# A change to a kernel

A Trainium2 kernel in Tile. Each change is traced through the code before it is run; then its result is given, and at the end why.

## The inputs

From the reference program:

~~~python
D_MODEL = 1024
BATCH = 1
SEQ = 1024
DEPTH = 2
LRU_WIDTH = D_MODEL
LRU_BLOCKS = 8
LRU_BLOCK = LRU_WIDTH // LRU_BLOCKS
CONV_WIDTH = 4
LRU_C = 8.0
HEAD_DIM = 64
N_Q_HEADS = D_MODEL // HEAD_DIM
N_KV_HEADS = 2
GQA_GROUP = N_Q_HEADS // N_KV_HEADS
ATTN_WIDTH = N_Q_HEADS * HEAD_DIM
KV_WIDTH = N_KV_HEADS * HEAD_DIM
WINDOW = 128
REL_BUCKETS = 32
REL_MAX_DIST = 128
CHUNK = 128
GMLP_WIDTH = 2 * D_MODEL
GMLP_GROUPS = 8
GMLP_GROUP_DIM = GMLP_WIDTH // GMLP_GROUPS
EPS = 1e-6
N_EVEN = (DEPTH + 1) // 2
N_ODD = DEPTH // 2
IN_A_SPLITS = (LRU_WIDTH, LRU_WIDTH, ATTN_WIDTH, KV_WIDTH, KV_WIDTH, ATTN_WIDTH)
IN_A_WIDTH = sum(IN_A_SPLITS)
OUT_A_WIDTH = LRU_WIDTH + ATTN_WIDTH
IN_C_WIDTH = 3 * GMLP_WIDTH
kernel_name = "hybrid_rglru_swa_sink_chunked_gmlp"
~~~

The reference program's inputs, by name, type and shape:

~~~text
x: float32 [1, 1024, 1024]
norm_a: float32 [1, 1024]
w_in_a: float32 [1, 1024, 4352]
conv_w: float32 [1, 4, 1024]
conv_b: float32 [1, 1024]
gate_a_w: float32 [1, 8, 128, 128]
gate_a_b: float32 [1, 1024]
gate_x_w: float32 [1, 8, 128, 128]
gate_x_b: float32 [1, 1024]
lru_lambda: float32 [1, 1024]
q_norm_g: float32 [1, 64]
k_norm_g: float32 [1, 64]
sinks: float32 [1, 16]
w_out_a: float32 [1, 2048, 1024]
rel_bias: float32 [32, 16]
norm_c: float32 [1, 1024]
w_in_c: float32 [1, 1024, 6144]
ln_v_g: float32 [1, 2048]
ln_v_b: float32 [1, 2048]
spatial_w: float32 [1, 8, 128, 128]
spatial_b: float32 [1, 8, 128]
w_out_c: float32 [1, 2048, 1024]
~~~

## The kernel

This version passes the check below. Parts that the changes do not touch are left out, as marked.

~~~python
import math
from contextlib import ExitStack
import numpy as np
import concourse.bass as bass
import concourse.tile as tile
from concourse import mybir
from concourse.masks import make_identity
from concourse._compat import with_exitstack
F32 = mybir.dt.float32
F32R = mybir.dt.float32r
AF = mybir.ActivationFunctionType
ALU = mybir.AluOpType
AX = mybir.AxisListType
ET = mybir.EngineType
P = 128
S = 1024
D = 1024
NT = S // P
KT = D // P
HD = 64
NH = 16
NKV = 2
EPS = 1e-6
SPLIT_STEPS = {(c, b): i + 4 * c for c in range(3) for b, i in ((2, 7), (3, 8), (4, 9), (6, 10))}
SPLIT_STEPS.update({(3, 1): 19, (3, 2): 20, (3, 3): 21, (3, 6): 22})
NEG = -1.0e30
C_ZA, C_GA, C_Q, C_K, C_V, C_GB = 0, 1024, 2048, 3072, 3200, 3328
W_IN_A = 4352
GW = 2048
NDIST = 383
R_CONV_W, R_CONV_B, R_GAB, R_GXB, R_LAM, R_LNG, R_LNB = 0, 32, 40, 48, 56, 64, 80
N_ROWS = 96
def bc(ap, pos, n):
    dims = [list(d) for d in ap.ap]
    dims.insert(pos, [0, n])
    return bass.AP(tensor=ap.tensor, offset=ap.offset, ap=dims)
def flip(ap):
    dims = [list(d) for d in ap.ap]
    step, n = dims[-1]
    dims[-1] = [-step, n]
    return bass.AP(tensor=ap.tensor, offset=ap.offset + step * (n - 1), ap=dims)
def rows_bc(ap, n):
    return bass.AP(tensor=ap.tensor, offset=ap.offset, ap=[[0, P], [1, n]])
# ... lines 44 to 48 left out
):
# ... lines 50 to 53 left out
    const = ctx.enter_context(tc.tile_pool(name="const", bufs=1))
    big = ctx.enter_context(tc.tile_pool(name="big", bufs=16))
    wpool = ctx.enter_context(tc.tile_pool(name="wpool", bufs=5))
    rawpool = ctx.enter_context(tc.tile_pool(name="rawpool", bufs=2))
    ps = ctx.enter_context(tc.tile_pool(name="ps", bufs=8, space=bass.MemoryType.PSUM))
    dram = ctx.enter_context(tc.tile_pool(name="dram", bufs=1, space=bass.MemoryType.DRAM))
    def bank(name):
        return ps.tile([P, 512], F32, tag="p", name=name)
    def big_tile(dt, name):
        return big.tile([P, 2048], dt, tag="m", name=name)
    specs = []
    index = {}
    def add_spec(key, src):
        index[key] = len(specs)
        specs.append(src)
    def cols_k4(w, kh, c0):
        return w[kh * 512:(kh + 1) * 512, c0:c0 + 256].rearrange("(k p) c -> p k c", p=P)
    def cols_k8(w, c0):
        return w[:, c0:c0 + P].rearrange("(k p) c -> p k c", p=P)
    def cols_k2(w, r0, c0):
        return w[r0:r0 + 256, c0:c0 + 512].rearrange("(k p) c -> p k c", p=P)
# ... lines 75 to 90 left out
    def fetch_weights(i):
        for j in range(len(raws), min(i, last_spec[0]) + 1):
            raws[j] = rawpool.tile([P, specs[j].shape[1], specs[j].shape[2]], F32, tag="raw", name=f"raw{j}")
            nc.sync.dma_start(out=raws[j], in_=specs[j])
    def load_weights(i, prefetch=True):
        for j in range(len(wtiles), min(i, last_spec[0]) + 1):
            fetch_weights(j)
            hi = wpool.tile(list(raws[j].shape), F32R, tag="wh", name=f"wh{j}")
            lo = wpool.tile(list(raws[j].shape), F32R, tag="wl", name=f"wl{j}")
            nc.scalar.copy(out=hi, in_=raws[j])
            nc.vector.tensor_tensor(out=lo, in0=raws[j], in1=hi.bitcast(F32), op=ALU.subtract)
            wtiles.append((hi, lo))
            if prefetch:
                fetch_weights(j + 2)
    def weight(*key):
        i = index[key]
        load_weights(i + ahead[0])
        return wtiles[i]
    def mm3(acc, lh, ll, rh, rl, first, last, shared=False):
        nc.tensor.matmul(acc, lhsT=lh, rhs=rh, start=first, stop=False, skip_group_check=shared)
        nc.tensor.matmul(acc, lhsT=lh, rhs=rl, start=False, stop=False, skip_group_check=shared)
        nc.tensor.matmul(acc, lhsT=ll, rhs=rh, start=False, stop=last, skip_group_check=shared)
    ident = const.tile([P, P], F32, name="ident")
    make_identity(nc, ident)
    half_neg = const.tile([P, 8], F32, name="half_neg")
    nc.vector.memset(half_neg, -0.5)
    pair_ones = const.tile([P, 2], F32, name="pair_ones")
# ... lines 118 to 120 left out
    def power_rsqrt(dst, mean, width, name):
        m = small.tile([P, width], F32, tag="rsq", name=name)
        nc.vector.tensor_scalar(out=m, in0=mean[0], scalar1=mean[1], scalar2=EPS, op0=ALU.mult, op1=ALU.add)
        nc.gpsimd.tensor_tensor(out=dst, in0=m, in1=half_neg[:, :width], op=ALU.pow)
    small = ctx.enter_context(tc.tile_pool(name="small", bufs=4))
    def norm_square(xt, t, pool):
        xs = pool.tile([P, D], F32, tag="x4k", name=f"nxs{t}", bufs=3)
        ss = small.tile([P, 1], F32, tag="nss", name=f"nss{t}")
        nc.scalar.activation(out=xs, in_=xt, func=AF.Square, accum_out=ss)
        return xs, ss
    def norm_root(ss, t):
        rs = small.tile([P, 1], F32, tag="nrs", name=f"nrs{t}")
        power_rsqrt(rs, (ss, 1.0 / D), 1, f"nm{t}")
        return rs
    def norm_rs(xt, t, pool):
        xs, ss = norm_square(xt, t, pool)
        return xs, norm_root(ss, t)
    def norm_mul(xt, xs, rs, gain, parts=1):
        n = D // parts
        for i in range(parts):
            sl = slice(i * n, (i + 1) * n)
            nc.vector.scalar_tensor_tensor(out=xs[:, sl], in0=xt[:, sl], scalar=rs, in1=gain[:, sl],
                                           op0=ALU.mult, op1=ALU.mult)
    def h_tiles(tag):
        return [[[big_tile(F32R, f"{tag}{part}{i}{j}").rearrange("p (k s) -> p k s", k=4) for j in range(2)]
                 for i in range(2)] for part in "hl"]
    def h_at(hs, k, s0, n):
        return hs[k // 4][s0 // 512][:, k % 4, s0 % 512:s0 % 512 + n]
    def norm_transpose(xs, name, hh, hl, t):
        for i in range(2):
            pt = bank(f"pt{name}_{i}")
            for k in range(4):
                nc.tensor.transpose(pt[:, k * P:(k + 1) * P], xs[:, (4 * i + k) * P:(4 * i + k + 1) * P], ident)
            src = pt.rearrange("p (k s) -> p k s", k=4)
            c0 = (t % 4) * P
            dst_h = hh[i][t // 4][:, :, c0:c0 + P]
            dst_l = hl[i][t // 4][:, :, c0:c0 + P]
            nc.scalar.copy(out=dst_h, in_=src)
            nc.vector.tensor_tensor(out=dst_l, in0=src, in1=dst_h.bitcast(F32), op=ALU.subtract)
            yield src
    def proj_stationary_w(acc, key, hh, hl, s0, k0=0, k1=8):
        wh, wl = weight(*key)
        for k in range(k0, k1):
            mm3(acc, wh[:, k, :], wl[:, k, :], h_at(hh, k, s0, 512), h_at(hl, k, s0, 512),
                k == 0, k == 7)
    hh, hl = h_tiles("h")
    cols = const.tile([P, N_ROWS], F32, name="cols")
    sink_bc = const.tile([P, NH], F32, name="sink_bc")
    gk2 = const.tile([P, HD], F32, name="gk2")
    c_full = const.tile([P, 8], F32, name="c_full")
    c_half = const.tile([P, 8], F32, name="c_half")
    rdram = dram.tile([NH, 384], F32, name="rdram")
    x1dram = dram.tile([S, D], F32, name="x1dram")
    vdram = dram.tile([8, P, NT, 256], F32, name="vdram")
    ydram = dram.tile([8, P, 2, S], F32, name="ydram")
    p0 = ExitStack()
    pre = p0.enter_context(tc.tile_pool(name="pre", bufs=1, reuse_waits="tile"))
    xps = {}
    def load_x(t):
        if t % 2 == 0:
            xps[t // 2] = big_tile(F32, f"xp{t // 2}").rearrange("p (t c) -> p t c", t=2)
        xt = xps[t // 2][:, t % 2, :]
        nc.sync.dma_start(out=xt, in_=x[t * P:(t + 1) * P, :])
        return xt
    manual = tc.manual_schedule(engines={ET.Activation, ET.DVE, ET.Pool, ET.SP})
    manual.__enter__()
    xts = [load_x(0), load_x(1)]
    gain_a = pre.tile([P, D], F32, name="gain_a")
# ... lines 189 to 191 left out
    gq_bc = pre.tile([P, HD], F32, name="gq_bc")
    gk_bc = pre.tile([P, HD], F32, name="gk_bc")
# ... lines 194 to 199 left out
    kv_rows = pre.tile([P, NT, 256], F32, name="kv_rows")
    def kv_pass(t, w_part, h_part, first, last):
        if first:
            kst[t] = bank(f"pk{t}")
        hs = (hh, hl)[h_part]
        for kh in range(2):
            w = weight("kv", kh)[w_part]
            for k in range(4):
                kk = kh * 4 + k
                nc.tensor.matmul(kst[t][:, :256], lhsT=h_at(hs, kk, t * P, P), rhs=w[:, k, :],
                                 start=first and kk == 0, stop=last and kk == 7)
    def kv_raw(t):
        kraw = kv_rows[:, t, :]
        nc.scalar.copy(out=kraw, in_=kst[t][:, :256])
        sq = pre.tile([P, P], F32, tag="ksq", name=f"ksq{t}", bufs=2)
        nc.vector.tensor_tensor(out=sq, in0=kraw[:, :P], in1=kraw[:, :P], op=ALU.mult)
        ss = small.tile([P, 2], F32, tag="kss", name=f"kss{t}")
        nc.vector.tensor_reduce(out=ss, in_=sq.rearrange("p (h d) -> p h d", d=HD), axis=AX.X, op=ALU.add)
        rs = small.tile([P, 2], F32, tag="krs", name=f"krs{t}")
        power_rsqrt(rs, (ss, 1.0 / HD), 2, f"km{t}")
        kst[t] = kraw, rs
    def v_split():
        v = kv_rows[:, :, P:2 * P].rearrange("p b (h d) -> p b h d", d=HD)
        more = pre.tile([P, NT - 1, NKV, HD], F32, name="v_diff")
        nc.scalar.copy(out=v_all[:, :, :, 0, :], in_=v)
        nc.gpsimd.tensor_tensor(out=more, in0=v[:, :NT - 1], in1=v[:, 1:], op=ALU.subtract)
        nc.gpsimd.tensor_tensor(out=v_all[:, :, :, 1, :], in0=v, in1=v_all[:, :, :, 0, :].bitcast(F32), op=ALU.subtract)
        nc.scalar.copy(out=v_more[:, 1:, :, 0, :], in_=more)
        nc.gpsimd.tensor_tensor(out=v_more[:, 1:, :, 1, :], in0=more, in1=v_more[:, 1:, :, 0, :].bitcast(F32),
                                op=ALU.subtract)
    def k_norm(t):
        kraw, rs = kst[t]
        kn = pre.tile([P, 2, HD], F32, tag="kn", name=f"kn{t}", bufs=2)
        for h in range(2):
            nc.vector.scalar_tensor_tensor(out=kn[:, h, :], in0=kraw[:, h * HD:(h + 1) * HD],
                                           scalar=rs[:, h:h + 1], in1=gk2, op0=ALU.mult, op1=ALU.mult)
        ks_h = pre.tile([P, 2, 2, HD], F32R, tag="ks_h", name=f"ks_h{t}", bufs=2)
        ks_l = pre.tile([P, 2, 2, HD], F32R, tag="ks_l", name=f"ks_l{t}", bufs=2)
        nc.scalar.copy(out=ks_h, in_=bc(kn, 2, 2))
        nc.gpsimd.tensor_tensor(out=ks_l, in0=bc(kn, 2, 2), in1=ks_h.bitcast(F32), op=ALU.subtract)
        kst[t] = ks_h, ks_l
    def k_transpose(t, ks_h, ks_l):
        pt = bank(f"pkt{t}")
        for h in range(2):
            for r, ks in enumerate((ks_h, ks_l)):
                nc.tensor.transpose(pt[:, (2 * h + r) * P:(2 * h + r + 1) * P],
                                    ks[:, h].bitcast(F32).rearrange("p r d -> p (r d)"), ident)
        for h in range(2):
            nc.scalar.copy(out=kt[h][:, :, t * P:(t + 1) * P],
                           in_=pt[:, h * 256:(h + 1) * 256].rearrange("p (r s) -> p r s", r=2))
    def col(r0, n):
        return cols[:, r0 + n:r0 + n + 1]
    rel_ext = pre.tile([33, NH], F32, name="rel_ext")
    oh = pre.tile([33, NDIST + 1], F32, name="oh")
    rows = pre.tile([N_ROWS, P], F32, name="rows")
    nc.vector.memset(rel_ext, NEG)
    def load_consts():
        nc.sync.dma_start(out=sink_bc, in_=rows_bc(sinks[0], NH))
        nc.sync.dma_start(out=rel_ext[0:32, :], in_=rel_bias)
        nc.sync.dma_start(out=oh, in_=onehot)
        for r0, src in ((R_CONV_B, conv_b), (R_GAB, gate_a_b), (R_GXB, gate_x_b), (R_LAM, lru_lambda)):
            nc.sync.dma_start(out=rows[r0:r0 + 8, :], in_=src[0].rearrange("(k p) -> k p", p=P))
        for r0, src in ((R_LNG, ln_v_g), (R_LNB, ln_v_b)):
            nc.sync.dma_start(out=rows[r0:r0 + 16, :], in_=src[0].rearrange("(k p) -> k p", p=P))
        nc.sync.dma_start(out=rows[R_CONV_W:R_CONV_W + 32, :],
                          in_=conv_w[0].rearrange("w (k p) -> (w k) p", p=P))
    def tail_consts():
        pb = bank("pb")
        nc.tensor.matmul(pb[:NH, :NDIST + 1], lhsT=rel_ext, rhs=oh, start=True, stop=True)
        rsb = pre.tile([NH, NDIST + 1], F32, name="rsb")
        nc.vector.tensor_copy(out=rsb, in_=pb[:NH, :NDIST + 1])
        nc.sync.dma_start(out=rdram, in_=rsb)
        pr = bank("pr")
        nc.tensor.transpose(pr[:, :N_ROWS], rows, ident[:N_ROWS, :N_ROWS])
        nc.vector.tensor_copy(out=cols, in_=pr[:, :N_ROWS])
    gb_acc = {}
    yb = [None] * 4
    def gb_step(c, f, half, khalf):
        if yb[c] is None:
            yb[c] = big_tile(F32, f"yb{c}").rearrange("p (f s) -> p f s", f=2)
        if khalf == 0:
            gb_acc[0] = bank(f"gb{c}_{f}_{half}")
        acc = gb_acc[0]
        proj_stationary_w(acc, ("gb", 2 * c + f), hh, hl, half * 512, khalf * 4, khalf * 4 + 4)
        return (yb[c][:, f, half * 512:(half + 1) * 512], acc) if khalf == 1 else None
    def gb_silu(c):
        nc.scalar.activation(out=yb[c], in_=yb[c], func=AF.Silu)
    def gb_part(c, f, half):
        for kh in range(2):
            evac = gb_step(c, f, half, kh)
        nc.scalar.copy(out=evac[0], in_=evac[1])
    def decay_consts():
        lam = cols[:, R_LAM:R_LAM + 8]
        sp = [const.tile([P, 8], F32, name=f"sp{i}") for i in range(5)]
# ... lines 294 to 311 left out
    def norm_next(t):
        if t < NT:
            xsr[t] = norm_rs(xts[t], t, pre)
    def mul_next(t):
        if t < NT:
            norm_mul(xts[t], *xsr[t], gain_a, parts=2 if t < 2 else 1)
    def transpose_next(t):
        if t < NT:
            list(norm_transpose(xsr[t][0], t, hh, hl, t))
# ... lines 321 to 336 left out
    for t in range(NT):
# ... lines 338 to 341 left out
        else:
# ... lines 343 to 347 left out
            k_norm(t - 1)
            if t == 2 or t == 3:
                load_weights(t)
            kv_pass(t, 0, 1, False, True)
        if t == 3:
            tail_consts()
        if t == 3 or t == 4:
            gb_part(0, t - 3, 0)
        if t >= 2:
# ... lines 357 to 365 left out
    decay_consts()
    manual.__exit__(None, None, None)
    p0.close()
    p1 = ExitStack()
    at = p1.enter_context(tc.tile_pool(name="at", bufs=2, reuse_waits="tile"))
# ... lines 371 to 373 left out
    def bias_tile(hp):
        if hp not in bias_tiles:
            bt = at.tile([P, 2, 256], F32, tag="bias", name=f"bias{hp}")
            src = bass.AP(tensor=rdram.tensor, offset=rdram.offset + hp * 2 * 384,
                          ap=[[1, P], [384, 2], [1, 256]])
            nc.sync.dma_start(out=bt, in_=src)
            bias_tiles[hp] = bt
        return bias_tiles[hp]
    q_state = {}
    def q_step(hc, j):
        c, half = divmod(hc, 2)
        p, kh = divmod(j, 2)
        if kh == 0:
            q_state["acc"] = bank(f"pq{hc}_{p}")
        proj_stationary_w(q_state["acc"], ("q", c, p), hh, hl, half * 512, kh * 4, kh * 4 + 4)
        return kh == 1
    def q_parts(hc, p):
        acc = q_state["acc"]
        if p == 0:
            q_state[hc] = at.tile([P, 4, 4, P], F32R, tag="qs", name=f"qs{hc}"), []
        qs = q_state[hc][0]
        def block(p0):
            return flip(acc[p0:p0 + HD, :].rearrange("p (b s) -> p b s", b=4))
        sq = at.tile([P, 4, P], F32, tag="sq", name=f"sq{hc}_{p}", bufs=1)
# ... lines 398 to 404 left out
    def q_stats(hc, p, sq):
        acc = bank(f"st{hc}_{p}")
        for b in range(4):
            nc.tensor.matmul(acc[:, 2 * b:2 * b + 2], lhsT=sq[:, b, :], rhs=pair_ones, start=True, stop=True)
        m = small.tile([P, 8], F32, tag="qm", name=f"qm{hc}_{p}", bufs=2)
        rs = small.tile([P, 8], F32, tag="qrs", name=f"qrs{hc}_{p}", bufs=5)
        rms = small.tile([P, 8], F32, tag="qrms", name=f"qrms{hc}_{p}", bufs=5)
        nc.vector.tensor_scalar(out=m, in0=acc[:, :8], scalar1=1.0 / HD, scalar2=EPS, op0=ALU.mult, op1=ALU.add)
        nc.gpsimd.tensor_tensor(out=rs, in0=m, in1=half_neg, op=ALU.pow)
        nc.gpsimd.tensor_tensor(out=rms, in0=m, in1=rs, op=ALU.mult)
        q_state[hc][1].append((rs, rms))
    def att_bias(u):
        c, b = units[u]
        k0 = 0 if b else P
        e = at.tile([P, 4, 256], F32, tag="e", name=f"e{u}", bufs=3)
# ... lines 420 to 429 left out
    def att_s(u):
# ... lines 431 to 437 left out
        mx = small.tile([P, 4], F32, tag="mx", name=f"mx{u}")
        nm = small.tile([P, 4], F32, tag="nm", name=f"nm{u}")
        sums = small.tile([P, 4], F32, tag="sums", name=f"sums{u}")
# ... lines 441 to 457 left out
        es = small.tile([P, 4], F32, tag="es", name=f"es{u}")
        nc.vector.tensor_tensor(out=es, in0=sink_bc[:, 4 * c:4 * c + 4], in1=nm, op=ALU.add)
        st["nm"], st["sums"], st["es"] = nm, sums, es
    def att_exp(u):
        st = state[u]
        e = st["e"][:, :, st["k0"]:256]
        nc.scalar.activation(out=st["es"], in_=st["es"], func=AF.Exp)
        for h in range(4):
            nc.scalar.activation(out=e[:, h], in_=e[:, h], func=AF.Exp,
                                 bias=st["nm"][:, h:h + 1], accum_out=st["sums"][:, h:h + 1])
    def att_add(u):
        e, st = state[u]["e"], state[u]
        p = st["p"] = e[:, :, 0:P] if units[u][1] else e[:, :, P:256]
        if units[u][1]:
            nc.gpsimd.tensor_tensor(out=p, in0=p, in1=e[:, :, P:256], op=ALU.add)
    def att_scale(u):
        st = state[u]
        p = st["p"]
        den = small.tile([P, 4], F32, tag="den", name=f"den{u}")
        nc.vector.tensor_tensor(out=den, in0=st["sums"], in1=st["es"], op=ALU.add)
        nc.vector.reciprocal(out=den, in_=den)
        nc.vector.tensor_tensor(out=p, in0=p, in1=bc(den, 2, P), op=ALU.mult)
    def att_pt(u):
# ... lines 481 to 485 left out
        ph, pl = [at.tile([P, 2, 2, P], F32R, tag=f"p{r}", name=f"p{r}{u}", bufs=1) for r in "hl"]
# ... lines 487 to 490 left out
        if units[u][1]:
            for r, part in zip("hl", st["parts"]):
                m = at.tile([P, 512], F32R, tag=f"m{r}", name=f"m{r}{u}", bufs=1)
# ... lines 494 to 496 left out
    def att_pv(u):
        c, b = units[u]
        st = state[u]
        acc = bank(f"pv{u}")
        terms = [(v_all, part) for part in st["parts"]] + [(v_more, part) for part in st["before"]]
        for n, (v, part) in enumerate(terms):
            nc.tensor.matmul(acc, lhsT=v[:, b, c // 2].rearrange("p r d -> p (r d)"), rhs=part, start=n == 0,
                             stop=n == len(terms) - 1)
        ot = at.tile([P, 256], F32, tag="ot", name=f"ot{u}", bufs=1)
        nc.scalar.copy(out=ot[0:HD, :], in_=acc[HD:P, 0:256])
        nc.scalar.copy(out=ot[HD:P, :], in_=acc[0:HD, 256:512])
        st["acc"], st["ot"] = acc, ot
    def att_out(u):
        c, b = units[u]
        acc, ot = state[u]["acc"], state[u]["ot"]
        nc.vector.tensor_tensor(out=ot[0:HD, :], in0=acc[0:HD, 0:256], in1=ot[0:HD, :], op=ALU.add)
        nc.vector.tensor_tensor(out=ot[HD:P, :], in0=acc[HD:P, 256:512], in1=ot[HD:P, :], op=ALU.add)
        y = yb[c][:, :, b * P:(b + 1) * P]
        nc.gpsimd.tensor_tensor(out=y, in0=flip(ot.rearrange("p (j s) -> p j s", j=2)), in1=y, op=ALU.mult)
        state[u] = None
    za0 = [None]
    mix_acc = {}
    def mix_a_part(n, kind, half, khalf):
        if khalf == 0:
            mix_acc[n, kind, half] = bank(f"{kind}{n}_{half}")
        proj_stationary_w(mix_acc[n, kind, half], (kind, n), hh, hl, half * 512, khalf * 4, khalf * 4 + 4)
    def mix_a_product(n, kind):
        for half in range(2):
            for kh in range(2):
                mix_a_part(n, kind, half, kh)
    def mix_a_first(b):
        if b == 0:
            za0[0] = big_tile(F32, "za0").rearrange("p (i s) -> p i s", i=2)
        i, half, kh = b // 4, (b // 2) % 2, b % 2
        mix_a_part(0, ("za", "ga")[i], half, kh)
        return (za0[0][:, i, half * 512:(half + 1) * 512], mix_acc[0, ("za", "ga")[i], half]) if kh else None
    NU = len(units)
    manual = tc.manual_schedule(engines={ET.Activation, ET.DVE, ET.Pool})
    manual.__enter__()
    for j in range(2):
        q_step(0, j)
# ... lines 538 to 548 left out
    for t in range(NU + 2):
# ... lines 550 to 583 left out
        if t >= 2:
            att_out(t - 2)
    manual.__exit__(None, None, None)
    p1.close()
    const_c = ctx.enter_context(tc.tile_pool(name="const_c", bufs=1))
    def load_x1(src, tiles):
        for i in range(len(tiles), len(tiles) + 2):
            xt = big_tile(F32, "x1").rearrange("p (t c) -> p t c", t=2)
            nc.sync.dma_start(out=xt, in_=src[i * 256:(i + 1) * 256, :].rearrange("(t p) c -> p t c", p=P))
            tiles.append(xt)
    def split_a(hi, lo, src):
        hi, lo = [part.rearrange("p (k s) -> p k s", k=2) for part in (hi, lo)]
        nc.scalar.copy(out=hi, in_=src)
        nc.vector.tensor_tensor(out=lo, in0=src, in1=hi.bitcast(F32), op=ALU.subtract)
        return hi, lo
    def split_b(src, name):
        hi = wpool.tile([P, 2, 512], F32R, tag="wh", name=f"wh_{name}")
        lo = wpool.tile([P, 2, 512], F32R, tag="wl", name=f"wl_{name}")
        nc.scalar.copy(out=hi, in_=src)
        nc.vector.tensor_tensor(out=lo, in0=src, in1=hi.bitcast(F32), op=ALU.subtract)
        return hi, lo
    def load_quarter(alloc, w, r0, nh):
        ts = []
        for j in range(2):
            ts.append(alloc(j))
            nc.sync.dma_start(out=ts[j], in_=cols_k2(w, r0 + 256 * j, nh * 512))
        return ts
    def raw_quarter(w, r0, nh, name):
        return load_quarter(lambda j: rawpool.tile([P, 2, 512], F32, tag="raw", name=f"{name}{j}"), w, r0, nh)
    def winograd(acc_tiles, pool_of, w, parts, b11, first_a, done, after, finish):
# ... lines 614 to 619 left out
        t = [b11[0], None]
        b = {}
        xs = {}
        loaded = [0]
        def load_b(s):
            while loaded[0] <= min(s, len(turns) - 1):
                i, n = turns[loaded[0]]
                for name in needs[i]:
                    kh, nh = int(name[1]) - 1, int(name[2]) - 1
                    b[n, name] = load_quarter(
                        lambda j: pool_of().tile([P, 2, 512], F32, tag="braw", name=f"{name}_{i}{n}_{j}", bufs=4),
                        w, parts[n][0] + kh * 512, nh)
                if (i, n) == (1, 0):
                    t[1] = load_quarter(lambda j: pool_of().tile([P, 2, 512], F32, tag="t1", name=f"b11_{j}", bufs=2),
                                        w, parts[1][0], 0)
                loaded[0] += 1
        def combine(eng, dst, p, q, op):
            for j in range(2):
                eng.tensor_tensor(out=dst[j], in0=p[j], in1=q[j], op=op)
        def quarter(n, kh, h):
            return [parts[n][1](2 * kh + j)[:, :, h * 512:(h + 1) * 512] for j in range(2)]
        def sums_a(n, i):
            a11, a21, a12, a22 = [quarter(n, kh, h) for kh in range(2) for h in range(2)]
            if i == 1:
                xs[n] = [pool_of().tile([P, 2, 512], F32, tag="x4k", name=f"sa{n}_{j}", bufs=3) for j in range(2)]
                combine(nc.vector, xs[n], a21, a22, add)
            elif i == 2:
                combine(nc.vector, a21, a11, a21, sub)
                combine(nc.vector, a11, xs[n], a11, sub)
            else:
                combine(nc.vector, a12, a12, a11, sub)
        early = {1: [(0, 1)], 2: [(0, 2)], 3: [(1, 1)], 4: [(1, 2)], 5: [(0, 4)], 7: [(1, 4)]}
        def sources(i, n):
            if i == 0:
                return quarter(n, 0, 0), b11[n], None
            if i == 1:
                return quarter(n, 1, 0), b[n, "b21"], None
            if i == 2:
                return xs[n], t[n], (b[n, "b12"], t[n])
            if i == 3:
                return quarter(n, 0, 0), t[n], (b[n, "b22"], t[n])
            if i == 4:
                return quarter(n, 1, 0), b[n, "b22"], None
            if i == 5:
                return quarter(n, 0, 1), b[n, "b11"], (t[n], b[n, "b11"])
            return quarter(n, 1, 1), t[n], (b[n, "b21"], t[n])
        def operands(s):
            load_b(s + 1)
            src_a, src_b, of = sources(*turns[s])
            pa, pb = [], []
            for j in range(2):
                if of:
                    nc.vector.tensor_tensor(out=src_b[j], in0=of[0][j], in1=of[1][j], op=sub)
                if s == 0 and j == 0:
                    pa.append(first_a)
                else:
                    parts_tile = big_tile(F32R, f"wa{s}_{j}")
                    pa.append(split_a(parts_tile[:, :1024], parts_tile[:, 1024:], src_a[j]))
                pb.append(split_b(src_b[j], f"w{s}_{j}"))
            return pa, pb
        sets = {}
        manual = tc.manual_schedule(engines={ET.Activation, ET.DVE, ET.Pool, ET.SP})
        manual.__enter__()
        ops = operands(0)
        count = len(turns)
        for s, (i, n) in enumerate(turns):
            nxt = operands(s + 1) if s + 1 < count else None
            if s != 5:
                for args in early.get(s, []):
                    sums_a(*args)
            pa, pb = ops
            bank_set, adds, (ih, nh) = plan[i]
            if not adds and n == 0:
                sets[bank_set] = [bank(f"m{s}_{m}") for m in range(4)]
            accs = sets[bank_set]
            order = [(j, m) for m in range(4) for j in range(2)] if s == count - 1 else \
                [(j, m) for j in range(2) for m in range(4)]
            for j, m in order:
                for k in range(2):
                    sl = slice(m * P, (m + 1) * P)
                    mm3(accs[m], pa[j][0][:, k, sl], pa[j][1][:, k, sl], pb[j][0][:, k, :], pb[j][1][:, k, :],
                        not adds and n == 0 and j == 0 and k == 0, n == 1 and j == 1 and k == 1, shared=True)
                if j == 1 and n == 1:
                    tok = 4 * ih + m
                    dst = acc_tiles[tok // 2][:, tok % 2, nh * 512:(nh + 1) * 512]
                    nc.vector.tensor_tensor(out=dst, in0=accs[m], in1=dst, op=add)
                    if i in (1, 4, 5, 6):
                        done(tok, nh, dst)
                after(s, j, m)
            if s == 5:
                for args in early[s]:
                    sums_a(*args)
            ops = nxt
        finish()
        manual.__exit__(None, None, None)
    ahead[0] = 4
    ya = [None] * 4
    p3 = ExitStack()
    ma = p3.enter_context(tc.tile_pool(name="ma", bufs=1, reuse_waits="tile"))
    def mix_a_conv(n):
        if n == 0:
            z = za0[0][:, 0, :]
        else:
            z = ma.tile([P, S], F32, tag="z", name=f"z{n}")
            for h in range(2):
                nc.scalar.copy(out=z[:, h * 512:(h + 1) * 512], in_=mix_acc[n, "za", h])
        xa = ma.tile([P, S], F32, tag="xa", name=f"xa{n}", bufs=2)
        nc.scalar.activation(out=xa, in_=z, func=AF.Identity, scale=col(R_CONV_W + 24, n), bias=col(R_CONV_B, n))
        for d in range(1, 4):
            nc.vector.scalar_tensor_tensor(out=xa[:, d:], in0=z[:, :S - d], scalar=col(R_CONV_W + 8 * (3 - d), n),
                                           in1=xa[:, d:], op0=ALU.mult, op1=ALU.add)
        return xa
    def mix_a_split(n, xa):
        xh = ma.tile([P, S], F32R, tag="xh", name=f"xh{n}")
        xl = ma.tile([P, S], F32R, tag="xl", name=f"xl{n}")
        nc.scalar.copy(out=xh, in_=xa)
        nc.vector.tensor_tensor(out=xl, in0=xa, in1=xh.bitcast(F32), op=ALU.subtract)
        return xa, xh, xl
    def mix_a_silu(n):
        sg = ma.tile([P, S], F32, tag="sg", name=f"sg{n}")
        if n % 2 == 0:
            ya[n // 2] = big_tile(F32, f"ya{n // 2}").rearrange("p (f s) -> p f s", f=2)
        y = ya[n // 2][:, n % 2, :]
        for h in range(2):
            sl = slice(h * 512, (h + 1) * 512)
            ga = mix_acc[n, "ga", h] if n else za0[0][:, 1, sl]
            nc.scalar.activation(out=sg[:, sl], in_=ga, func=AF.Sigmoid)
            nc.vector.tensor_tensor(out=y[:, sl], in0=ga, in1=sg[:, sl], op=ALU.mult)
        return y
    def mix_a_gate_weights(n):
        gr = ma.tile([P, 2, P], F32, tag="gr", name=f"gr{n}")
        nc.sync.dma_start(out=gr[:, 0, :], in_=gate_a_w[0, n])
        nc.sync.dma_start(out=gr[:, 1, :], in_=gate_x_w[0, n])
        gh = ma.tile([P, 2, P], F32R, tag="gh", name=f"gh{n}")
        gl = ma.tile([P, 2, P], F32R, tag="gl", name=f"gl{n}")
        nc.scalar.copy(out=gh, in_=gr)
        nc.vector.tensor_tensor(out=gl, in0=gr, in1=gh.bitcast(F32), op=ALU.subtract)
        return gh, gl
    def mix_a_gates(n, xa, xh, xl, weights=None):
        gh, gl = weights or mix_a_gate_weights(n)
        r = ma.tile([P, S], F32, tag="r", name=f"r{n}", bufs=2)
        it = ma.tile([P, S], F32, tag="it", name=f"it{n}")
        for j, (dst, brow) in enumerate(((r, R_GAB), (it, R_GXB))):
            for h in range(2):
                sl = slice(h * 512, (h + 1) * 512)
                acc = bank(f"gt{n}_{j}_{h}")
                mm3(acc, gh[:, j, :], gl[:, j, :], xh[:, sl], xl[:, sl], True, True)
                nc.scalar.activation(out=dst[:, sl], in_=acc, func=AF.Sigmoid, bias=col(brow, n))
        return r, it, xa
    def mix_a_tanh(n, r):
        em = ma.tile([P, S], F32, tag="sg", name=f"em{n}")
        nc.scalar.activation(out=em, in_=r, func=AF.Tanh, scale=c_half[:, n:n + 1])
        return em
    def mix_a_scan(n, r, it, xa, em=None):
        em = em or mix_a_tanh(n, r)
        nc.scalar.activation(out=r, in_=r, func=AF.Exp, scale=c_full[:, n:n + 1])
        nc.vector.scalar_tensor_tensor(out=em, in0=r, scalar=1.0, in1=em, op0=ALU.add, op1=ALU.mult)
        nc.gpsimd.tensor_tensor(out=it, in0=it, in1=xa, op=ALU.mult)
        nc.vector.scalar_tensor_tensor(out=r, in0=em, scalar=2.0, in1=em, op0=ALU.add, op1=ALU.mult)
        nc.scalar.activation(out=r, in_=r, func=AF.Sqrt, scale=-1.0)
        nc.vector.tensor_scalar(out=em, in0=em, scalar1=1.0, scalar2=None, op0=ALU.add)
        nc.vector.tensor_tensor(out=it, in0=it, in1=r, op=ALU.mult)
        nc.vector.tensor_tensor_scan(out=r, data0=em, data1=it, initial=0.0, op0=ALU.mult, op1=ALU.add)
        return r
    def mix_a_out(y, r):
        nc.gpsimd.tensor_tensor(out=y, in0=y, in1=r, op=ALU.mult)
    manual = tc.manual_schedule(engines={ET.Activation, ET.DVE})
    manual.__enter__()
    for half, kh in ((0, 1), (1, 0), (1, 1)):
        mix_a_part(2, "za", half, kh)
    conv = mix_a_conv(0)
    split = mix_a_split(0, conv)
    weights = mix_a_gate_weights(0)
    ys = [mix_a_silu(0)]
    conv = mix_a_conv(1)
    for kh in range(2):
        mix_a_part(2, "ga", 0, kh)
    gates = mix_a_gates(0, *split, weights)
    ys.append(mix_a_silu(1))
    em = mix_a_tanh(0, gates[0])
    split = mix_a_split(1, conv)
    manual.__exit__(None, None, None)
    mix_a_out(ys[0], mix_a_scan(0, *gates, em))
    for kh in range(2):
        mix_a_part(2, "ga", 1, kh)
    conv = mix_a_conv(2)
    gates = mix_a_gates(1, *split)
    split = mix_a_split(2, conv)
    mix_a_out(ys[1], mix_a_scan(1, *gates))
    for n in range(3, 8):
        mix_a_product(n, "za")
        conv = mix_a_conv(n)
        if n < 7:
            y = mix_a_silu(n - 1)
        gates = mix_a_gates(n - 1, *split)
        split = mix_a_split(n, conv)
        r = mix_a_scan(n - 1, *gates)
        if n < 7:
            mix_a_out(y, r)
        if n < 6:
            mix_a_product(n, "ga")
    mix_a_product(6, "ga")
    mix_a_out(mix_a_silu(6), r)
    r = mix_a_scan(7, *mix_a_gates(7, *split))
    b11 = raw_quarter(w_out_a, 1024, 0, "rawa")
    first = split_a(ma.tile([P, S], F32R, tag="xh", name="first_a0"), ma.tile([P, S], F32R, tag="xl", name="first_a1"),
                    yb[0][:, :, 0:512])
    mix_a_product(7, "ga")
    mix_a_out(mix_a_silu(7), r)
    p3.close()
    p4 = ExitStack()
    late = {"po": p4.enter_context(tc.tile_pool(name="po", bufs=1, reuse_waits="tile"))}
    h1h, h1l = [[None] * 2 for _ in range(2)], [[None] * 2 for _ in range(2)]
    st_all = const_c.tile([P, NT, 8, 6], F32, name="st_all")
    def v_stats(t, g, src):
        for i in range(2):
            nc.vector.bn_stats(out=st_all[:, t, g + i, :], in_=src[:, i * 256:(i + 1) * 256])
    def v_tile(t):
        acc = bank(f"v0_{t}")
        for k in range(8):
            wh, wl = weight("v", k // 2)
            mm3(acc, h_at(h1h, k, t * P, P), h_at(h1l, k, t * P, P), wh[:, k % 2, :], wl[:, k % 2, :],
                k == 0, k == 7)
        vst = late["vp"].tile([P, 1024], F32, tag="vst", name=f"vst{t}", bufs=4)[:, :512]
        nc.scalar.copy(out=vst, in_=acc)
        v_stats(t, 0, acc)
        nc.sync.dma_start(out=vdram[0:2, :, t, :].rearrange("g p c -> p g c"),
                          in_=vst.rearrange("p (g c) -> p g c", g=2))
    def x1_row(t):
        return x1[t // 2][:, t % 2, :]
    def norm_c_transpose(t):
        for hs, part in ((h1h, "h"), (h1l, "l")):
            for i in range(2):
                if hs[i][t // 4] is None:
                    hs[i][t // 4] = big_tile(F32R, f"g{part}{i}{t // 4}").rearrange("p (k s) -> p k s", k=4)
        return list(norm_transpose(x1_row(t), f"c{t}", h1h, h1l, t))
    def x1_done(t, nh, dst):
        if nh == 1 - t // 4:
            xt = x1_row(t)
            nc.sync.dma_start(out=x1dram[t * P:(t + 1) * P, :], in_=xt)
            ss = norm_square(xt, f"c{t}", late["po"])[1]
            rs = []
            norms.append([0, lambda: rs.append(norm_root(ss, f"c{t}")),
                          lambda: norm_mul(xt, xt, rs[0], late["gain_c"])])
    norms = []
    def norms_step(least):
        for one in norms:
            one[0] += 1
            if one[0] > least and len(one) > 1:
                one.pop(1)()
    def out_a_after(s, j, m):
        norms_step(1)
        if s == 0 and j == 0 and m == 0:
            load_x1(x, x1)
        if s == 7 and (j, m) == (0, 0):
            late["gain_c"] = late["po"].tile([P, D], F32, tag="gain_c", name="gain_c")
            nc.sync.dma_start(out=late["gain_c"], in_=rows_bc(norm_c[0], D))
        if s == 12 and j == 1 and m in (1, 3):
            norm_c_transpose(m // 2)
        if s == 13 and j == 1 and m in (0, 1):
            norm_c_transpose(2 + m)
    b11_tile = big_tile(F32, "b11a").rearrange("p (j k s) -> p j k s", j=2, k=2)
    b11 = b11, load_quarter(lambda j: b11_tile[:, j], w_out_a, 0, 0)
    x1 = []
    load_x1(x, x1)
    winograd(x1, lambda: late["po"], w_out_a, [(1024, yb.__getitem__), (0, ya.__getitem__)], b11, first, x1_done,
             out_a_after, lambda: [norms_step(0) for _ in range(2)])
    last_spec[0] = len(specs) - 1
    p4.close()
    p5 = ExitStack()
    late["vp"] = p5.enter_context(tc.tile_pool(name="vp", bufs=1, reuse_waits="tile"))
    tsum = [[None] * 2 for _ in range(4)]
    t2_tiles = [late["vp"].tile([P, 2, 4, P], F32, tag=f"vsum{i}", name=f"t2w{i}") for i in range(2)]
    t2_whole = [t2_tiles[i // 2][:, i % 2] for i in range(4)]
    def token_split(i, c, src):
        for r, part in enumerate("hl"):
            if tsum[i][r] is None:
                tsum[i][r] = big_tile(F32R, f"t{i}{part}").rearrange("p (k s) -> p k s", k=4)
        hi, lo = [part[:, :, c * P:(c + 1) * P] for part in tsum[i]]
        nc.scalar.copy(out=hi, in_=src)
        nc.vector.tensor_tensor(out=lo, in0=src, in1=hi.bitcast(F32), op=ALU.subtract)
    def token_sums(c, banks):
        b12, b22 = banks
        b11h, b11l = [part[0][0][:, :, c * P:(c + 1) * P].bitcast(F32) for part in (h1h, h1l)]
        t1, t3 = [late["vp"].tile([P, 4, P], F32, tag="sum", name=f"t{i}w{c}", bufs=4) for i in (1, 3)]
        t2 = t2_whole[c]
        nc.scalar.copy(out=t3, in_=b12)
        nc.vector.tensor_tensor(out=t1, in0=b12, in1=b11h, op=ALU.subtract)
        nc.vector.tensor_tensor(out=t1, in0=t1, in1=b11l, op=ALU.subtract)
        nc.vector.tensor_tensor(out=t2, in0=b22, in1=t1, op=ALU.subtract)
        token_split(0, c, t1)
        nc.vector.tensor_tensor(out=t3, in0=b22, in1=t3, op=ALU.subtract)
        token_split(1, c, t2)
        token_split(2, c, t3)
    def token_sum_last(c):
        b21h, b21l = [part[1][0][:, :, c * P:(c + 1) * P].bitcast(F32) for part in (h1h, h1l)]
        t2 = t2_whole[c]
        nc.vector.tensor_tensor(out=t2, in0=b21h, in1=t2, op=ALU.subtract)
        nc.vector.tensor_tensor(out=t2, in0=t2, in1=b21l, op=ALU.add)
        token_split(3, c, t2)
    def v_operands(vc):
        raw = []
        for d in range(2):
            for kh in range(2):
                pool, tag = (late["vp"], f"raw{kh}") if d else (rawpool, "raw")
                raw.append(pool.tile([P, 4, 256], F32, tag=tag, name=f"rawv{vc}_{d}{kh}"))
                nc.sync.dma_start(out=raw[-1], in_=cols_k4(w_in_c, kh, GW + vc * 512 + d * 256))
        a11, a12, a21, a22 = raw
        sums, ops = [], []
        def make(i):
            if i == 2:
                sums.extend(late["vp"].tile([P, 4, 256], F32, tag=f"vsum{j}", name=f"vs{vc}_{j}") for j in range(2))
                nc.vector.tensor_tensor(out=sums[0], in0=a21, in1=a22, op=ALU.add)
                nc.vector.tensor_tensor(out=sums[1], in0=sums[0], in1=a11, op=ALU.subtract)
            elif i == 4:
                nc.vector.tensor_tensor(out=a11, in0=a11, in1=a21, op=ALU.subtract)
            elif i == 5:
                nc.vector.tensor_tensor(out=a12, in0=a12, in1=sums[1], op=ALU.subtract)
            src = [a11, a12, *sums[::-1], a11, a12, a22][i] if i > 1 else raw[i]
            hi = wpool.tile([P, 4, 256], F32R, tag="wh", name=f"whv{vc}_{i}")
            lo = wpool.tile([P, 4, 256], F32R, tag="wl", name=f"wlv{vc}_{i}")
            nc.scalar.copy(out=hi, in_=src)
            nc.vector.tensor_tensor(out=lo, in0=src, in1=hi.bitcast(F32), op=ALU.subtract)
            ops.append((hi, lo))
        return ops, make
    manual = tc.manual_schedule(engines={ET.Activation, ET.DVE, ET.Pool, ET.SP})
    manual.__enter__()
    for t in range(4):
        v_tile(t)
        token_sums(t, norm_c_transpose(4 + t))
    for t in range(4, NT):
        v_tile(t)
        if t == 4:
            ops, make = v_operands(1)
            make(0)
        token_sum_last(t - 4)
    b11, b21, b22 = [(h1h[i][j], h1l[i][j]) for i, j in ((0, 0), (1, 0), (1, 1))]
    bops = {"b11": b11, "b21": b21, "b22": b22, "t1": tsum[0], "t2": tsum[1], "t3": tsum[2], "t4": tsum[3]}
    plan = [(0, False, "b11"), (1, False, "b21"), (0, True, "t2"), (2, False, "t1"), (0, True, "t3"), (2, True, "b22"),
            (0, True, "t4")]
    def run(steps):
        for f, *args in steps:
            f(*args)
    def v_chunk(vc, ops, steps):
        sets = [[bank(f"v{vc}_{j}_{i}") for i in range(2)] for j in range(3)]
        vs = [late["vp"].tile([P, 1024], F32, tag="vst", name=f"vst{vc}_{j}", bufs=4) for j in range(4)]
        for i, (j, adds, bop) in enumerate(plan):
# ... lines 967 to 975 left out
            for h in range(2):
                dst = vs[q][:, h * 512:(h + 1) * 512]
                if first or i == 6:
                    nc.scalar.copy(out=dst, in_=sets[j][h])
                else:
# ... lines 981 to 988 left out
    def group_operands(kind, g):
        c0 = (2 * GW if kind == "g" else 0) + g * 256
        raw = []
        for kh in range(2):
            raw.append(rawpool.tile([P, 4, 256], F32, tag="raw", name=f"raw{kind}{g}_{kh}"))
# ... lines 994 to 997 left out
        def add_up(i):
            sums.append(late["vp"].tile([P, 4, P], F32, tag="sum", name=f"s{i}{kind}{g}", bufs=4))
            p, q, op = ((a21, a22, ALU.add), (sums[0], a11, ALU.subtract), (a11, a21, ALU.subtract),
                        (a12, sums[1 % len(sums)], ALU.subtract))[i]
            nc.vector.tensor_tensor(out=sums[i], in0=p, in1=q, op=op)
        def split(i):
            srcs = (a11, a12) if i == 0 else (a22,) if i == 3 else (sums[1], sums[0]) if i == 1 else sums[2:]
            hi = wpool.tile([P, 2, 4, P], F32R, tag="wh", name=f"wh{kind}{g}_{i}")
            lo = wpool.tile([P, 2, 4, P], F32R, tag="wl", name=f"wl{kind}{g}_{i}")
            for j, src in enumerate(srcs):
                nc.scalar.copy(out=hi[:, j], in_=src)
                nc.vector.tensor_tensor(out=lo[:, j], in0=src, in1=hi[:, j].bitcast(F32), op=ALU.subtract)
                ops.append((hi[:, j], lo[:, j]))
        steps = {0: [(add_up, 0), (add_up, 1)], 1: [(split, 0), (add_up, 2)], 2: [(add_up, 3)], 3: [(split, 1)],
                 5: [(split, 2)], 6: [(split, 3)]}
        return ops, steps
    order = [(kind, g) for g in range(8) for kind in "gu"]
# ... lines 1015 to 1019 left out
        def load_next():
            if vc < 3:
                v_chunk_steps["next"] = v_operands(vc + 1)
            else:
                following.extend(group_operands(*order[0]))
                for i, part in {0: 2, 1: 2, 2: 3, 3: 3, 5: 5, 6: 6}.items():
                    steps.setdefault(part, []).extend(following[1].get(i, []))
        def make_next(i):
            v_chunk_steps["next"][1](i)
# ... lines 1029 to 1040 left out
    gp = late["vp"] = p5.enter_context(tc.tile_pool(name="gp", bufs=1, reuse_waits="tile"))
    mv = const.tile([P, NT, 2], F32, name="mv")
    rstd = const.tile([P, NT], F32, name="rstd")
    for t in range(NT):
        nc.vector.bn_aggr(out=mv[:, t, :], in_=st_all[:, t].rearrange("p a b -> p (a b)"))
    shift = const.tile([P, NT], F32, name="shift")
    power_rsqrt(rstd, (mv[:, :, 1], 1.0), NT, "lnm")
    nc.vector.scalar_tensor_tensor(out=shift, in0=mv[:, :, 0], scalar=-1.0, in1=rstd, op0=ALU.mult, op1=ALU.mult)
    ws_raw = gp.tile([P, 8, P], F32, name="ws_raw")
    sb_all = gp.tile([P, 8 * P], F32, name="sb_all")
    ws_t = gp.tile([P, 8, P], F32, name="ws_t")
    offset = gp.tile([P, 16, P], F32, name="offset")
    ones = gp.tile([P, P], F32, name="ones")
# ... lines 1054 to 1056 left out
    def spatial_mask():
        nc.gpsimd.affine_select(out=ws_raw, in_=ws_raw, pattern=[[0, 8], [-1, P]], compare_op=ALU.is_ge, fill=0.0,
                                base=0, channel_multiplier=1)
    def spatial_transpose(i):
        pt = bank(f"pw{i}")
        for j in range(4):
            nc.tensor.transpose(pt[:, j * P:(j + 1) * P], ws_raw[:, 4 * i + j, :], ident)
        nc.scalar.copy(out=ws_t[:, 4 * i:4 * i + 4, :], in_=pt.rearrange("p (g t) -> p g t", g=4))
    def spatial_offset(i):
        pr = bank(f"rw{i}")
        nc.tensor.matmul(pr, lhsT=ones, rhs=ws_t[:, 4 * i:4 * i + 4, :].rearrange("p g t -> p (g t)"), start=True,
                         stop=True)
        for j in range(8):
            g = 4 * i + j // 2
            nc.vector.scalar_tensor_tensor(out=offset[:, 8 * i + j, :], in0=pr[:, (j // 2) * P:(j // 2 + 1) * P],
                                           scalar=col(R_LNB, 8 * i + j), in1=sb_all[:, g * P:(g + 1) * P],
                                           op0=ALU.mult, op1=ALU.add)
    vgs = {}
    def load_v(g):
        vgs[g] = big_tile(F32, f"vg{g}").rearrange("p (t c) -> p t c", t=NT)
        nc.sync.dma_start(out=vgs[g], in_=vdram[g])
    def group_norm(t, g):
        vv = vgs[g][:, t, :]
        nc.scalar.activation(out=vv, in_=vv, func=AF.Identity, scale=rstd[:, t:t + 1], bias=shift[:, t:t + 1])
    def group_product(kind, g, ops, done, steps):
        accs = [bank(f"{kind}{g}_{i}") for i in range(3)]
        for i, (j, adds, bop) in enumerate(plan):
            acc = accs[j]
            (ah, al), (bh, bl) = ops[i], bops[bop]
            for k in range(4):
                mm3(acc, ah[:, k, :], al[:, k, :], bh[:, k, :], bl[:, k, :], not adds and k == 0, k == 3, shared=True)
            done(i, acc)
            run(steps.get(i, []))
# ... lines 1090 to 1092 left out
        def done(i, acc):
            if i in (0, 2, 3):
                nc.scalar.copy(out={0: c11, 2: c12, 3: c22}[i], in_=acc)
            elif i == 6:
                nc.scalar.activation(out=c21, in_=acc, func=AF.Silu)
            else:
                c = {1: c11, 4: c22, 5: c12}[i]
                nc.vector.tensor_tensor(out=c, in0=acc, in1=c, op=ALU.add)
                nc.scalar.activation(out=c, in_=c, func=AF.Silu)
        group_product("g", g, ops, done, steps)
        return sg
    def group_u(g, ops, sg, steps):
        us = [gp.tile([P, 512], F32, tag="ug", name=f"ug{g}_{i}", bufs=4) for i in range(4)]
        c11, c12, c21, c22 = us
        gates = [sg[:, d, h, :] for d in range(2) for h in range(2)]
        def done(i, acc):
            if i in (0, 2, 3):
                nc.scalar.copy(out={0: c11, 2: c12, 3: c22}[i], in_=acc)
            elif i == 6:
                nc.vector.tensor_tensor(out=c21, in0=acc, in1=gates[2], op=ALU.mult)
            else:
                j = {1: 0, 4: 3, 5: 1}[i]
                nc.vector.tensor_tensor(out=us[j], in0=acc, in1=us[j], op=ALU.add)
                nc.vector.tensor_tensor(out=us[j], in0=us[j], in1=gates[j], op=ALU.mult)
        group_product("u", g, ops, done, steps)
        return us
    def group_spatial(g, d, half, ug):
        y = gp.tile([P, 4, P], F32, tag="yt", name=f"yt{g}_{d}_{half}", bufs=2)
        acc = bank(f"s{g}_{d}_{half}")
        for i in range(4):
            nc.tensor.matmul(acc[:, i * P:(i + 1) * P], lhsT=vgs[g][:, half * 4 + i, d * P:(d + 1) * P],
                             rhs=ws_t[:, g, :], start=True, stop=True)
        nc.vector.scalar_tensor_tensor(out=y, in0=acc.rearrange("p (c t) -> p c t", c=4), scalar=col(R_LNG, 2 * g + d),
                                       in1=bc(offset[:, 2 * g + d, :], 1, 4), op0=ALU.mult, op1=ALU.add)
        nc.vector.tensor_tensor(out=ug, in0=y.rearrange("p c t -> p (c t)"), in1=ug, op=ALU.mult)
        nc.sync.dma_start(out=ydram[g, :, d, half * 512:(half + 1) * 512], in_=ug)
    yg = {}
    def load_y(g):
        yg[g] = big_tile(F32, f"yg{g}").rearrange("p (f s) -> p f s", f=2)
        nc.sync.dma_start(out=yg[g], in_=ydram[g])
    spatial = []
    load_v(0)
    for n, (kind, g) in enumerate(order):
        nxt, steps = following
        if kind == "g":
            for i, args in enumerate(spatial):
# ... lines 1139 to 1146 left out
        else:
# ... lines 1148 to 1153 left out
            spatial = [(g, d, half, us[2 * d + half]) for d, half in ((0, 0), (0, 1), (1, 1), (1, 0))]
        ops = nxt
        following = group_operands(*order[n + 2]) if n + 2 < len(order) else (None, {})
    load_y(0)
    for args in spatial:
        group_spatial(*args)
    manual.__exit__(None, None, None)
    b11 = raw_quarter(w_out_c, 0, 0, "rawc")
    load_y(1)
# ... lines 1163 to 1169 left out
    sp = ctx.enter_context(tc.tile_pool(name="sp", bufs=1, reuse_waits="tile"))
# ... lines 1171 to 1174 left out
    def store(t, n, dst):
        nc.sync.dma_start(out=out[t * P:(t + 1) * P, n * 512:(n + 1) * 512], in_=dst)
    def out_c_after(s, j, m):
        if s < 2 and j == 0 and m == 0:
            load_y(6 + s)
        if s == 2 and j == 0 and m == 0:
            load_x1(x1dram, x2)
# ... lines 1182 to 1198 left out
_INS = ['x', 'norm_a', 'w_in_a', 'conv_w', 'conv_b', 'gate_a_w', 'gate_a_b', 'gate_x_w', 'gate_x_b',
        'lru_lambda', 'q_norm_g', 'k_norm_g', 'sinks', 'w_out_a', 'rel_bias', 'norm_c', 'w_in_c', 'ln_v_g',
        'ln_v_b', 'spatial_w', 'spatial_b', 'w_out_c']
_OUTS = [((1, 1024, 1024), 'float32')]
def kernel(**inputs):
# ... lines 1204 to 1212 left out
    for name, a in given.items():
        arrays[f"in_{name}_dram"] = a
        args.append(nc.dram_tensor(f"in_{name}_dram", a.shape, _mybir.dt.from_np(a.dtype), kind="ExternalInput").ap())
    for i, (shape, dtype) in enumerate(_OUTS):
        dt = _mybir.dt.from_np(_np.dtype(dtype))
        args.append(nc.dram_tensor(f"out_{i}_dram", shape, dt, kind="ExternalOutput").ap())
# ... lines 1219 to 1224 left out
~~~

## The check

Each version is built for the chip and then run in the instruction-level simulator with its race detector on. The run must end, and the outputs must be finite and agree with the reference within bounds. A version can fail by a data race, a semaphore race, a deadlock, NaN or inf, wrong values, a read of memory that it has not written, or a refusal by the build. The simulator fills memory that was never written with NaN and refuses most reads of bytes that still belong to an earlier tile. Tile gives a tile its slot at its first write; tiles of one tag take their slots in the order in which the code first writes them, while other ready work may be reordered; a deadlock over slots is found when the kernel is built.

## Change 1, to the kernel above

~~~diff
--- before.py
+++ after.py
@@ -770,17 +770,21 @@
         em = ma.tile([P, S], F32, tag="sg", name=f"em{n}")
         nc.scalar.activation(out=em, in_=r, func=AF.Tanh, scale=c_half[:, n:n + 1])
         return em
-    def mix_a_scan(n, r, it, xa, em=None):
-        em = em or mix_a_tanh(n, r)
+    def mix_a_decay(n, r, it, xa, em):
         nc.scalar.activation(out=r, in_=r, func=AF.Exp, scale=c_full[:, n:n + 1])
         nc.vector.scalar_tensor_tensor(out=em, in0=r, scalar=1.0, in1=em, op0=ALU.add, op1=ALU.mult)
         nc.gpsimd.tensor_tensor(out=it, in0=it, in1=xa, op=ALU.mult)
         nc.vector.scalar_tensor_tensor(out=r, in0=em, scalar=2.0, in1=em, op0=ALU.add, op1=ALU.mult)
+    def mix_a_states(r, it, em):
         nc.scalar.activation(out=r, in_=r, func=AF.Sqrt, scale=-1.0)
         nc.vector.tensor_scalar(out=em, in0=em, scalar1=1.0, scalar2=None, op0=ALU.add)
         nc.vector.tensor_tensor(out=it, in0=it, in1=r, op=ALU.mult)
         nc.vector.tensor_tensor_scan(out=r, data0=em, data1=it, initial=0.0, op0=ALU.mult, op1=ALU.add)
         return r
+    def mix_a_scan(n, r, it, xa, em=None):
+        em = em or mix_a_tanh(n, r)
+        mix_a_decay(n, r, it, xa, em)
+        return mix_a_states(r, it, em)
     def mix_a_out(y, r):
         nc.gpsimd.tensor_tensor(out=y, in0=y, in1=r, op=ALU.mult)
     manual = tc.manual_schedule(engines={ET.Activation, ET.DVE})
@@ -797,15 +801,19 @@
     gates = mix_a_gates(0, *split, weights)
     ys.append(mix_a_silu(1))
     em = mix_a_tanh(0, gates[0])
+    weights = mix_a_gate_weights(1)
     split = mix_a_split(1, conv)
-    manual.__exit__(None, None, None)
-    mix_a_out(ys[0], mix_a_scan(0, *gates, em))
     for kh in range(2):
         mix_a_part(2, "ga", 1, kh)
+    mix_a_decay(0, *gates, em)
     conv = mix_a_conv(2)
-    gates = mix_a_gates(1, *split)
+    states = mix_a_states(*gates[:2], em)
+    nxt = mix_a_gates(1, *split, weights)
+    em = mix_a_tanh(1, nxt[0])
+    manual.__exit__(None, None, None)
+    mix_a_out(ys[0], states)
     split = mix_a_split(2, conv)
-    mix_a_out(ys[1], mix_a_scan(1, *gates))
+    mix_a_out(ys[1], mix_a_scan(1, *nxt, em))
     for n in range(3, 8):
         mix_a_product(n, "za")
         conv = mix_a_conv(n)
~~~

### Trace

1. The diff, hunk by hunk.
   - `mix_a_scan` is split in two. `mix_a_decay` holds the Exp, the Pool product and two DVE ops. `mix_a_states` holds the Sqrt, the add of 1, a product and the scan. The wrapper calls both. Buffers are r, it, xa and em (tag `sg`).
   - `mix_a_gate_weights(1)` moves before `mix_a_split(1, conv)`: tags `gr`, `gh`, `gl`, one slot each.
   - The two `mix_a_part(2, "ga", 1, kh)` calls now come before block 0's decay, inside the manual region: one PSUM bank.
   - `mix_a_conv(2)` goes between decay and states of block 0: tags `z` (1 slot), `xa` (2 slots).
   - Gates of block 1 and its tanh move inside the manual region: tags `r` (2), `it` (1), `sg` (1), four banks.
   - `mix_a_out(ys[0], states)`, `mix_a_split(2, conv)` and block 1's scan follow the exit.

2. Is the arithmetic of the split function unchanged? The decay part performs, in the old order, r=exp(c·r), em=(r+1)·em, it=it·xa, r=(em+2)·em. The states part performs r=sqrt(-r), em=em+1, it=it·r, then the scan into r. Concatenated, these are the eight old instructions. The wrapper passes `em` to both, so later blocks with `em=None` still create tanh first, once. `em = em or ...` on a tile was already evaluated for block 0. Same result for every n of the wrapper.

3. Do the new calls unpack correctly? `mix_a_gates` returns `r, it, xa`. `mix_a_decay(0, *gates, em)` gives n=0, r0, it0, xa0, em0. `mix_a_states(*gates[:2], em)` gives r0, it0, em0, matching `(r, it, em)`. `mix_a_gates(1, *split, weights)` receives xa1, xh1, xl1 and the pair for n=1, since `weights` was rebound before use. `mix_a_scan(1, *nxt, em)` receives r1, it1, xa1, em1. Here `em` was rebound to `mix_a_tanh(1, nxt[0])`, so block 1 does not reuse em0. The loop then begins with `split` for block 2, as before. `nxt` and `states` collide with no name read later in the printed code: `nxt` in `winograd` is local and the group loop assigns its own.

4. Gate weight slots. gr0 is read by the ACT copy and the DVE subtraction of `mix_a_gate_weights(0)`, both earlier than the DMA into gr1. gh0 and gl0 are read by the 12 matmuls of `mix_a_gates(0)`, traced before gh1's copy. Could ACT block at gh1 while PE needs a later ACT instruction? The four `gt0` banks are evacuated by sigmoids before tanh(0), hence before the gh1 copy. xh0 and xl0 exist earlier still. The wait points backward and closes.

5. Split 1 slots. xh1 and xl1 reuse the slots of xh0 and xl0, whose last readers are those same gates(0) matmuls. This position relative to gates(0) is old. xa1 was written by conv(1) in the second `xa` slot and its reader in split(1) follows.

6. Does conv(2) find an `xa` slot, now that it precedes states(0)? Live are xa0 and xa1. The last reader of xa0 is the Pool op `it = it * xa` in decay(0), printed before conv(2). It needs only it0 and xa0, both ready after gates(0) and conv(0). Pool is outside the manual list, but the op depends on nothing later. ACT's Identity write of xa2 waits for Pool and Pool does not wait for it. With conv(2) before decay(0) the cycle would have existed; it does not here. z2 takes z1's slot; z1 was last read by conv(1)'s DVE taps. conv(2) reads `mix_acc[2, "za", h]`, completed by the parts at the top of this region and the earlier (0,0) part.

7. Interleaving on DVE and ACT around conv(2). The DVE sequence is em0 product, r0 product, three taps on xa2, em0+1, it0 product, scan. Of the tiles of pool `ma`, the taps touch z2 and xa2 only. ACT runs Exp on r0, two z2 copies, Identity, then Sqrt on r0, which waits for the DVE r0 product. That is earlier than the taps on DVE, so there is no crossed wait. Same-engine dependences go through tiles and are tracked by Tile.

8. `it` with one slot: gates(1) writes it1 by ACT sigmoids. it0's last reader is the scan in states(0), traced before. Does ACT stand in front of what the scan needs? The scan needs it0·r0, which needs the Sqrt, which precedes gates(1) on ACT. No cycle. r1 takes the second `r` slot, so r0, awaiting `mix_a_out`, is not overwritten.

9. `sg` with one slot: the order of first writes is sg0, sg1, em0, em1. em1's tanh waits for em0's last reader, again the scan of block 0, which is earlier. In the loop, sg2 of `mix_a_silu(2)` waits for em1, last read by scan(1), traced before n=3. Closed.

10. PSUM. At gates(0) live banks are za2 (2), ga1 (2) and ga2_0 (1), so 5, with 3 for `gt0`; the fourth `gt0` waits for the first sigmoid, which is as before. silu(1) frees ga1 before ga2_1 is needed. The first-write order ga2_1 then `gt1` is the old one. At gates(1), at most za2, ga2 and `gt1` are 2+2+4=8, and conv(2) frees za2 before. Rows of ga2 stay until silu(2). No bank is shared, so no flag clears another group's bits.

11. Weight loads. Half 1 of ("ga", 2) uses the same index as half 0, so `load_weights(i + 4)` has already run up to its target and adds no ACT or DVE copies. The five `wpool` slots hold index i to i+4, and i's release follows half 1, before `mix_a_product(3, "za")` asks for i+5.

12. After the exit. `mix_a_out(ys[0], states)` reads r0 after the scan. r2 in gates(2) takes r0's slot after that Pool read. xh2 and xl2 wait for gates(1) matmuls, traced before. xa3 waits for xa1, released by decay(1)'s Pool op inside the scan before the loop. `ya` tiles keep the order of first writes on tag `m`: ya0 at silu(0), ya1 at silu(2).

13. Space and legality. No tag, shape or buffer count changes, so no space grows. Pool operands it0 and xa0 are SBUF, so its lack of PSUM access is respected. `decay_consts` is left out, but it fills `c_full` and `c_half` before this phase and is unchanged.

14. Weighing. No fault was found. The riskiest new access is the ACT write of it1 and em1 inside the fixed ACT order, closed by `states = mix_a_states(*gates[:2], em)` standing before `nxt = mix_a_gates(1, ...)`. Next is xa2, closed by `mix_a_decay(0, *gates, em)` before `mix_a_conv(2)`. The forecast is a pass.

Verdict before the run: it passes the check (chance of passing: 95 in 100).

### Result

The version passed the check.

## Why change 1 passed

A near version deadlocked:

~~~text
DeadlockException: Deadlock detected!
Tile it1_4307 (needed by I-4322, InstActivation from kernel.py::767) is waiting for a slot of tag 'it' of pool 'ma' (bufs=1); all of that tag's slots are held by it0_4230.
Tile r2_4426 (needed by I-4432, InstActivation from kernel.py::767) is waiting for a slot of tag 'r' of pool 'ma' (bufs=2); all of that tag's slots are held by r0_4229, r1_4306.
Tile wh30_4520 (needed by I-4522, InstTensorCopy from kernel.py::100) is waiting for a slot of tag 'wh' of pool 'wpool' (bufs=5); all of that tag's slots are held by wh25_4119, wh26_4125, wh27_4199, wh28_4350, wh29_4464.
[cut]
~~~

From that version to this one:

~~~diff
--- before.py
+++ after.py
@@ -808,6 +808,6 @@
     mix_a_decay(0, *gates, em)
     conv = mix_a_conv(2)
+    states = mix_a_states(*gates[:2], em)
     nxt = mix_a_gates(1, *split, weights)
-    states = mix_a_states(*gates[:2], em)
     em = mix_a_tanh(1, nxt[0])
     manual.__exit__(None, None, None)
~~~

The tightest place is the single `it` slot. Inside the manual region the Activation order is fixed as written. `it1` is first written by the second group of sigmoids in `mix_a_gates(1, ...)`, and it needs the slot of `it0`. The last readers of `it0` are the DVE product and the scan in `mix_a_states`, and both need the Sqrt of `r0`, an Activation instruction.

In this version `states = mix_a_states(*gates[:2], em)` stands before `nxt = mix_a_gates(1, *split, weights)`. The Sqrt therefore comes ahead of the `it1` sigmoids, and the scan can release `it0`.

The near version swaps these two lines. The first `it1` sigmoid then waits for a slot whose release needs a Sqrt behind it on the same fixed queue. The message says this: `it1_4307`, needed by an InstActivation, waits on tag `it` (bufs=1), held by `it0_4230`. The waits of `r2` and `wh30` are likely consequences, since `r0` and `r1` cannot be finished and later work stalls.

The deciding rule comes from the code and the message: in a manually ordered engine, a first write must not stand ahead of an instruction on that engine which its slot's release needs.

On a chip. No chip run of this version is shown, and a pass in the simulator leaves that open.

The trace in hindsight. Step 8 decided it, with the right question and the right chain from `it0` through the Sqrt.

Step 6 is false in "With conv(2) before decay(0) the cycle would have existed". The release of `xa0` needs the Pool product `it = it * xa`. It reads only `it0` and `xa0`, both already produced, and Pool is not in `engines={ET.Activation, ET.DVE}`. The printed dependences show no cycle there; that order is not run. For the same reason, step 14's closing line for `xa2` is not what protects it.

Step 11 rests partly on the left-out lines that set the spec order. The pass settles that doubt for the build.

To carry over. When work of two iterations is interleaved inside a manual schedule, check for each one-slot tag, and for each tag whose slots are all held, that every instruction needed to release the old tile stands before the new tile's first write on the same ordered engine, and count only engines that are in the manual list as ordered by it.
